# A change to a kernel

A Trainium2 kernel in Tile. Each change is traced through the code before it is run; then its result is given, and at the end why.

## The inputs

From the reference program:

~~~python
D_MODEL = 1024
BATCH = 1
SEQ = 256
DEPTH = 2
N_MIXERS = 2
N_POOL_GROUPS = 4
POOL_GROUP = D_MODEL // N_POOL_GROUPS
POOL_WINDOWS = (2, 4, 8, 16)
N_HEADS = 16
QK_NOPE = 64
QK_ROPE = 32
V_HEAD = 64
Q_LORA = D_MODEL // 4
KV_LORA = D_MODEL // 8
ROPE_THETA = 10000.0
D_FF = 11 * D_MODEL // 4
Q_BLOCK = 128
EPS = 1e-6
N_MOD = 9
N_POOL_LAYERS = (DEPTH + 1) // 2
N_MLA_LAYERS = DEPTH // 2
ATTN_SCALE = (QK_NOPE + QK_ROPE) ** -0.5
kernel_name = "hybrid_pool_mla_macaron_encoder"
_drawn_inputs = setup_inputs
def setup_inputs(seed: int = 0) -> dict:
    key = jax.random.key(seed)
    ks = jax.random.split(key, 20)
    n = jax.random.normal
    f32 = jnp.float32
    return {
        "x": n(ks[0], (BATCH, SEQ, D_MODEL), f32),
        "c": n(ks[1], (BATCH, D_MODEL), f32),
        "ada_w": n(ks[2], (DEPTH, D_MODEL, N_MOD * D_MODEL), f32) * (0.5 * D_MODEL ** -0.5),
        "ada_b": n(ks[3], (DEPTH, N_MOD * D_MODEL), f32) * 0.01,
        "norm_g": 1.0 + 0.05 * n(ks[4], (DEPTH, 6, D_MODEL), f32),
        "ffn_w_in": n(ks[5], (DEPTH, 2, D_MODEL, 2 * D_FF), f32) * D_MODEL ** -0.5,
        "ffn_w_out": n(ks[6], (DEPTH, 2, D_FF, D_MODEL), f32) * D_FF ** -0.5,
        "pool_w": n(ks[7], (N_POOL_LAYERS, N_POOL_GROUPS, POOL_GROUP, POOL_GROUP), f32) * POOL_GROUP ** -0.5,
        "pool_b": n(ks[8], (N_POOL_LAYERS, N_POOL_GROUPS, POOL_GROUP), f32) * 0.01,
        "pool_scale": 1.0 + 0.05 * n(ks[9], (N_POOL_LAYERS, D_MODEL), f32),
        "mla_w_in": n(ks[10], (N_MLA_LAYERS, D_MODEL, Q_LORA + KV_LORA + QK_ROPE), f32) * D_MODEL ** -0.5,
        "mla_q_norm": 1.0 + 0.05 * n(ks[11], (N_MLA_LAYERS, Q_LORA), f32),
        "mla_kv_norm": 1.0 + 0.05 * n(ks[12], (N_MLA_LAYERS, KV_LORA), f32),
        "mla_w_uq": n(ks[13], (N_MLA_LAYERS, Q_LORA, N_HEADS, QK_NOPE + QK_ROPE), f32) * Q_LORA ** -0.5,
        "mla_w_uk": n(ks[14], (N_MLA_LAYERS, KV_LORA, N_HEADS, QK_NOPE), f32) * KV_LORA ** -0.5,
        "mla_w_uv": n(ks[15], (N_MLA_LAYERS, KV_LORA, N_HEADS, V_HEAD), f32) * KV_LORA ** -0.5,
        "mla_w_o": n(ks[16], (N_MLA_LAYERS, N_HEADS * V_HEAD, D_MODEL), f32) * (N_HEADS * V_HEAD) ** -0.5,
    }
def setup_inputs(seed=0):
    import zlib
    import numpy as np
    out = dict(_drawn_inputs(seed))
    spreads = {}
    factors = {'pool_b': 4.215, 'mla_q_norm': 5.6}
    for name, (base, spread) in spreads.items():
        noise = np.random.default_rng([zlib.crc32(name.encode()), seed]).standard_normal(out[name].shape)
        drawn = base * np.exp(spread * noise) if base else spread * noise
        out[name] = __import__('jax').numpy.asarray(drawn.astype(out[name].dtype))
    for name, factor in factors.items():
        out[name] = (out[name] * factor).astype(out[name].dtype)
    return out
~~~

## The kernel

This version passes the check below. Parts that the changes do not touch are left out, as marked.

~~~python
import math
from contextlib import ExitStack
import numpy as np
import concourse.bass as bass
import concourse.tile as tile
from concourse import mybir
from concourse.masks import make_identity
from concourse._compat import with_exitstack
F32 = mybir.dt.float32
F32R = mybir.dt.float32r
AF = mybir.ActivationFunctionType
ALU = mybir.AluOpType
AX = mybir.AxisListType
P = 128
D = 1024
S = 256
NT = S // P
KD = D // P
DFF = 2816
CW = 256
NCH = DFF // CW
NMOD = 9
EPS = 1e-6
HEADS = 16
NG = 4
GW = D // NG
QL = 256
KVL = 128
WIN_COLS = QL + KVL + 64
N_HL = 12
N_RAW = 4
# ... lines 32 to 56 left out
):
    nc = tc.nc
    PSUM = bass.MemoryType.PSUM
    cpool = ctx.enter_context(tc.tile_pool(name="const", bufs=1))
    hlp = ctx.enter_context(tc.tile_pool(name="hl", bufs=N_HL))
    rawp = ctx.enter_context(tc.tile_pool(name="raw", bufs=N_RAW))
    rowp = ctx.enter_context(tc.tile_pool(name="row", bufs=2))
    smallp = ctx.enter_context(tc.tile_pool(name="small", bufs=2))
    statp = ctx.enter_context(tc.tile_pool(name="stat", bufs=4))
    psum = ctx.enter_context(tc.tile_pool(name="psum", bufs=2, space=PSUM))
    def hl_tile(name, dt=F32R):
        return hlp.tile([P, 2048], dt, tag="hl", name=name)
    def raw_tile(name):
        return rawp.tile([P, 2048], F32, tag="raw", name=name)
    def tr_tile(name):
        return psum.tile([P, 512], F32, tag="tr", name=name)
    def acc_tile(t, name):
        return psum.tile([P, 2, 512], F32, tag=f"acc{t}", name=name, bufs=1)
    def hT_tile(t, part, name):
        return rowp.tile([P, KD, P], F32R, tag=f"hT{part}{t}", name=name, bufs=1)
    def split(h, lo, src):
        nc.scalar.copy(h, src)
        nc.vector.tensor_sub(lo, src, h.bitcast(F32))
    def mm3(ps, lh, ll, rh, rl, first, last):
        nc.tensor.matmul(ps, lhsT=lh, rhs=rh, start=first, stop=False)
        nc.tensor.matmul(ps, lhsT=lh, rhs=rl, start=False, stop=False)
        nc.tensor.matmul(ps, lhsT=ll, rhs=rh, start=False, stop=last)
    c_col = cpool.tile([P, KD], F32, name="c_col")
    nc.sync.dma_start(c_col, c_in.rearrange("o (p k) -> p (o k)", k=KD))
    xt = [rowp.tile([P, D], F32, tag=f"x{t}", name=f"x{t}", bufs=1) for t in range(NT)]
    def load_x(t):
        nc.sync.dma_start(xt[t], x_in[0, t * P : (t + 1) * P, :])
    ident = cpool.tile([P, P], F32, name="ident")
    make_identity(nc, ident)
    ones = cpool.tile([P, P], F32, name="ones")
    nc.vector.memset(ones, 1.0)
    mhalf = cpool.tile([P, 1], F32, name="mhalf")
    nc.vector.memset(mhalf, -0.5)
    sc = cpool.tile([P, KD], F32, name="sc")
    nc.scalar.activation(sc, c_col, AF.Silu)
    cols = cpool.tile([P, 96 + 144 + 3], F32, name="cols")
    C_B = 96
    C_Q = 96 + 144
    C_KV = C_Q + 2
    def load_columns(parts, base):
        rows = smallp.tile([P, P], F32, tag="rows", name="rows", bufs=2)
        n = 0
        for ap in parts:
            r = ap.shape[0]
            nc.sync.dma_start(rows[n : n + r, :], ap)
            n += r
        def turn():
            ps = tr_tile("ps_cols")
            nc.tensor.transpose(ps[:, :n], rows[:n, :], ident[:n, :n])
            nc.vector.tensor_copy(cols[:, base : base + n], ps[:, :n])
        return turn
    turn_g = load_columns([norm_g.rearrange("l m (j p) -> (l m j) p", p=P)], 0)
    turn_b = load_columns([ada_b[0:1, :].rearrange("l (r p) -> (l r) p", p=P)], C_B)
    def load_columns_late():
        return load_columns(
            [
                ada_b[1:2, :].rearrange("l (r p) -> (l r) p", p=P),
                mla_q_norm.rearrange("l (r p) -> (l r) p", p=P),
                mla_kv_norm.rearrange("l (r p) -> (l r) p", p=P),
            ],
            C_B + 72,
        )
    class Bulk:
        def __init__(self):
            self.tasks = []
            self.loaded = 0
            self.highs = 0
            self.done = 0
            self.fin = []
            self.after = []
        def add(self, key, load, high, low, st=None):
            self.tasks.append((key, load, high, low, st))
        def index(self, key):
            return next((i for i, t in enumerate(self.tasks) if t[0] == key), -1)
        def raw(self, key):
            assert self.tasks[self.done][0] == key
            self.advance()
            self.done += 1
            self.highs = max(self.highs, self.done)
            return self.tasks[self.done - 1][4][0]
        def advance(self):
            while self.loaded < len(self.tasks) and self.loaded < self.done + N_RAW:
                self.tasks[self.loaded][1]()
                self.loaded += 1
        def high_to(self, i):
            while self.highs <= i:
                if self.tasks[self.highs][2] is not None:
                    self.tasks[self.highs][2]()
                self.highs += 1
        def step(self):
            self.advance()
            self.high_to(self.done)
            self.tasks[self.done][3]()
            self.done += 1
            self.advance()
        def high(self, key):
            i = self.index(key)
            assert i < self.done + N_RAW
            self.advance()
            self.high_to(i)
        def until(self, key):
            i = self.index(key)
            while self.done <= i:
                self.step()
        def soft(self, n):
            while n > 0 and self.done < len(self.tasks) and self.tasks[self.done][0][0] == "ada":
                self.step()
                n -= 1
        def finish_pe(self):
            self.after += [f() for f in self.fin]
            self.fin = []
        def finish(self):
            self.finish_pe()
            for f in self.after:
                f()
            self.after = []
    bulk = Bulk()
    def split_work(name, st, put, width=2048):
        def high():
            h = hl_tile(f"{name}H")
            nc.scalar.copy(h[:, :width], st[0][:, :width])
            st.append(h)
        def low():
            lo = hl_tile(f"{name}L")
            raw, h = st
            nc.vector.tensor_sub(lo[:, :width], raw[:, :width], h[:, :width].bitcast(F32))
            put(h, lo)
        return high, low
    mods = {}
    held = {}
    def ada_vector(layer, m, finish, hold=None, prefetch=None):
        st = {}
        wv = ada_w[layer].rearrange("(p k) n -> p k n", k=KD)
        def load(q):
            def go():
                if q == 1 and prefetch is not None:
                    prefetch()
                raw = raw_tile(f"ada{layer}{m}{q}")
                nc.sync.dma_start(
                    raw.rearrange("p (k n) -> p k n", k=2), wv[:, 2 * q : 2 * q + 2, m * D : (m + 1) * D]
                )
                st[q] = raw
            return go
        def compute(q):
            def go():
                rv = st.pop(q).rearrange("p (k n) -> p k n", k=2)
                if q == 0:
                    st["acc"] = rowp.tile([P, D], F32, tag="acc", name=f"aacc{layer}{m}")
                acc = st["acc"]
                for j in range(2):
                    ada_step(acc, rv[:, j, :], 2 * q + j)
                if q == 3:
                    if hold is None:
                        bulk.fin.append(lambda: finish(acc))
                    else:
                        held[hold] = lambda: finish(acc)
            return go
        return [(("ada", layer, m, q), load(q), None, compute(q)) for q in range(4)]
    def ada_half(layer, m, hf, accs):
        st = {}
        wv = ada_w[layer].rearrange("(p k) n -> p k n", k=KD)
        c0 = m * D + hf * 512
        def load(q):
            def go():
                raw = raw_tile(f"adah{m}{hf}{q}")
                nc.sync.dma_start(
                    raw.rearrange("p (k n) -> p k n", k=4), wv[:, 4 * q : 4 * q + 4, c0 : c0 + 512]
                )
                st[q] = raw
            return go
        def compute(q):
            def go():
                rv = st.pop(q).rearrange("p (k n) -> p k n", k=4)
                if m not in accs:
                    accs[m] = rowp.tile([P, D], F32, tag="acc", name=f"aacc{layer}{m}")
                acc = accs[m][:, hf * 512 : (hf + 1) * 512]
                for j in range(4):
                    ada_step(acc, rv[:, j, :], 4 * q + j)
                if q == 1:
                    bulk.fin.append(lambda: finish_cols(layer, m, range(hf * 4, hf * 4 + 4))(acc))
            return go
        return [(("adah", m, hf, q), load(q), None, compute(q)) for q in range(2)]
    def ada_step(acc, w, k):
        if k == 0:
            nc.vector.tensor_scalar(acc, w, sc[:, 0:1], None, op0=ALU.mult)
        else:
            nc.vector.scalar_tensor_tensor(acc, w, sc[:, k : k + 1], acc, op0=ALU.mult, op1=ALU.add)
    def finish_cols(layer, m, js=range(KD)):
        def go(acc):
            ps = tr_tile(f"ps_mod{layer}{m}")
            j0, n = js[0], len(js)
            for j in js:
                nc.tensor.matmul(
                    ps[:, j : j + 1],
                    lhsT=acc[:, (j - j0) * P : (j - j0 + 1) * P],
                    rhs=ones[:, 0:1],
                    start=True,
                    stop=True,
                )
            if (layer, m) not in mods:
                mods[layer, m] = cpool.tile([P, KD], F32, name=f"mod{layer}{m}")
            col = mods[layer, m][:, j0 : j0 + n]
            b = C_B + layer * 72 + m * KD + j0
            def after():
                nc.vector.tensor_add(col, ps[:, j0 : j0 + n], cols[:, b : b + n])
                if m % 3 == 1:
                    g = (layer * 6 + 2 * (m // 3)) * KD + j0
                    nc.vector.scalar_tensor_tensor(col, col, 1.0, cols[:, g : g + n], op0=ALU.add, op1=ALU.mult)
            return after
        return go
    def shift_scale(layer, sub):
        return ada_vector(layer, 3 * sub, finish_cols(layer, 3 * sub)) + ada_vector(
            layer, 3 * sub + 1, finish_cols(layer, 3 * sub + 1)
        )
    def gate(layer, sub, hold=None):
        m = 3 * sub + 2
        rows = []
        def prefetch():
            for hf in range(2):
                for ap in (
                    ada_b[layer : layer + 1, m * D + hf * 512 : m * D + (hf + 1) * 512],
                    norm_g[layer, 2 * sub + 1 : 2 * sub + 2, hf * 512 : (hf + 1) * 512],
                ):
                    r = rowp.tile([P, 512], F32, tag="bc", name="bc", bufs=4)
                    nc.sync.dma_start(r, ap.to_broadcast([P, 512]))
                    rows.append(r)
        def finish(acc):
            dst = rowp.tile([P, D], F32, tag="G", name=f"G{layer}{sub}", bufs=1)
            mods[layer, m] = dst
            pss = []
            for hf in range(2):
                ps = tr_tile(f"ps_row{layer}{m}{hf}")
                nc.tensor.matmul(ps, lhsT=ones, rhs=acc[:, hf * 512 : (hf + 1) * 512], start=True, stop=True)
                pss.append(ps)
            def after():
                for hf in range(2):
                    sl = slice(hf * 512, (hf + 1) * 512)
                    nc.vector.tensor_add(dst[:, sl], pss[hf], rows[2 * hf])
                    nc.vector.scalar_tensor_tensor(
                        dst[:, sl], dst[:, sl], 1.0, rows[2 * hf + 1], op0=ALU.add, op1=ALU.mult
                    )
            return after
        return ada_vector(layer, m, finish, hold, prefetch)
    def rstd(ss, k):
        ms = statp.tile([P, 1], F32, tag="ms", name="ms")
        nc.vector.scalar_tensor_tensor(ms, ss[:, 0:1], float(k * EPS), ss[:, 1:2], op0=ALU.add, op1=ALU.add)
        r = statp.tile([P, 1], F32, tag="r", name="r")
        nc.gpsimd.tensor_tensor(r, ms, mhalf, op=ALU.pow)
        return r
    def sumsq_half(ss, src, hf, scale):
        junk = rowp.tile([P, 512], F32, tag="junk", name="junk", bufs=1)
        nc.scalar.activation(
            junk, src[:, hf * 512 : (hf + 1) * 512], AF.Square, scale=scale, accum_out=ss[:, hf : hf + 1]
        )
    def post_norm(t, y, weight):
        ss = statp.tile([P, 2], F32, tag="ss", name="ss")
        for hf in range(2):
            sumsq_half(ss, y, hf, (1.0 / 32.0) / weight)
        return rstd(ss, 1.0 / (weight * weight))
    def post_add(t, y, r, G, last=False):
        tmp = rowp.tile([P, D], F32, tag="xr", name=f"tmp{t}")
        s2 = None if last else statp.tile([P, 2], F32, tag="ss", name="s2")
        for hf in range(2):
            sl = slice(hf * 512, (hf + 1) * 512)
            nc.vector.scalar_tensor_tensor(tmp[:, sl], y[:, sl], r, G[:, sl], op0=ALU.mult, op1=ALU.mult)
            nc.vector.tensor_add(xt[t][:, sl], xt[t][:, sl], tmp[:, sl])
            if last:
                nc.sync.dma_start(out[0, t * P : (t + 1) * P, sl], xt[t][:, sl])
            else:
                sumsq_half(s2, xt[t], hf, 1.0 / 32.0)
        return s2
    def post(t, y, weight, G, last=False):
        return post_add(t, y, post_norm(t, y, weight), G, last)
    def pre_xr(t, s2):
        r = rstd(s2, 1.0)
        xr = rowp.tile([P, D], F32, tag="xr", name=f"xr{t}")
        nc.scalar.activation(xr[:, 0:512], xt[t][:, 0:512], AF.Copy, scale=r)
        nc.vector.tensor_scalar(xr[:, 512:1024], xt[t][:, 512:1024], r, None, op0=ALU.mult)
        return xr
    def pre_half(t, hf, xr, hT, layer, sub, on_act):
        A, B = mods[layer, 3 * sub + 1], mods[layer, 3 * sub]
        hh, hl = hT
        ps = tr_tile(f"ps_h{t}{hf}")
        pv = ps.rearrange("p (j q) -> p j q", j=4)
        for j in range(4):
            kk = hf * 4 + j
            nc.tensor.transpose(pv[:, j, :], xr[:, kk * P : (kk + 1) * P], ident)
        h = rowp.tile([P, 512], F32, tag="hs", name=f"hs{t}{hf}", bufs=4)
        hv = h.rearrange("p (j q) -> p j q", j=4)
        bsl = slice(hf * 4, hf * 4 + 4)
        if on_act:
            for j in range(4):
                kk = hf * 4 + j
                nc.scalar.activation(
                    hv[:, j, :], pv[:, j, :], AF.Identity, bias=B[:, kk : kk + 1], scale=A[:, kk : kk + 1]
                )
        else:
            nc.vector.tensor_mul(hv, pv, A[:, bsl].unsqueeze(2).to_broadcast([P, 4, P]))
            nc.vector.tensor_add(hv, hv, B[:, bsl].unsqueeze(2).to_broadcast([P, 4, P]))
        def high():
            if on_act:
                nc.vector.tensor_copy(hh[:, bsl, :], hv)
            else:
                nc.scalar.copy(hh[:, bsl, :], hv)
        def low():
            nc.vector.tensor_sub(hl[:, bsl, :], hv, hh[:, bsl, :].bitcast(F32))
        return high, low, h
    def new_hT(t):
        return hT_tile(t, "H", f"hTH{t}"), hT_tile(t, "L", f"hTL{t}")
    def pre(t, xr, layer, sub):
        hT = new_hT(t)
        h0, l0, _ = pre_half(t, 0, xr, hT, layer, sub, True)
        h1, l1, _ = pre_half(t, 1, xr, hT, layer, sub, False)
        h0()
        h1()
        l0()
        l1()
        return hT
    def acc2d(a):
        return a.rearrange("p h n -> p (h n)")
    class FFN:
        def __init__(self, layer, fi):
            self.layer, self.fi = layer, fi
            self.wi, self.wo = {}, {}
            self.acc = {}
            self.st = {}
        def task_in(self, c, q):
            wi = ffn_w_in[self.layer, self.fi].rearrange("(k p) (u n) -> p k u n", p=P, u=2)
            st = []
            def load():
                raw = raw_tile(f"wi{c}{q}")
                rv = raw.rearrange("p (k u n) -> p k u n", k=4, u=2)
                for u in range(2):
                    nc.sync.dma_start(rv[:, :, u, :], wi[:, 4 * q : 4 * q + 4, u, c * CW : (c + 1) * CW])
                st.append(raw)
            def put(h, lo):
                self.wi[c, q] = (h.rearrange("p (k n) -> p k n", k=4), lo.rearrange("p (k n) -> p k n", k=4))
            return (("wi", self.layer, self.fi, c, q), load, *split_work(f"wi{c}{q}", st, put), st)
        def task_out(self, c):
            wo = ffn_w_out[self.layer, self.fi].rearrange("(a p) d -> p a d", p=P)
            st = []
            def load():
                raw = raw_tile(f"wo{c}")
                nc.sync.dma_start(raw.rearrange("p (a d) -> p a d", a=2), wo[:, 2 * c : 2 * c + 2, :])
                st.append(raw)
            def put(h, lo):
                self.wo[c] = (h.rearrange("p (a d) -> p a d", a=2), lo.rearrange("p (a d) -> p a d", a=2))
            return (("wo", self.layer, self.fi, c), load, *split_work(f"wo{c}", st, put))
        def plan(self, ada, first_chunk=0):
            ada = list(ada)
            slots = list(range(max(1, first_chunk - 1), NCH - 1))
            per = {c: len(ada) * (i + 1) // len(slots) - len(ada) * i // len(slots) for i, c in enumerate(slots)}
            seq = []
            take = lambda n: [ada.pop(0) for _ in range(min(n, len(ada)))]
            for c in range(first_chunk, NCH):
                if c == 2:
                    seq += [self.task_out(1)]
                seq += [self.task_in(c, 0), self.task_in(c, 1)]
                n = per.get(c - 1, 0)
                seq += take(n // 2)
                if c > 0 and c != 2:
                    seq += [self.task_out(c - 1)]
                seq += take(n - n // 2)
            seq += take(len(ada)) + [self.task_out(NCH - 1)]
            for t in seq:
                bulk.add(*t)
        def need_in(self, c, q):
            bulk.until(("wi", self.layer, self.fi, c, q))
        def high_in(self, c, q):
            bulk.high(("wi", self.layer, self.fi, c, q))
        def high_out(self, c):
            bulk.high(("wo", self.layer, self.fi, c))
        def need_out(self, c):
            bulk.until(("wo", self.layer, self.fi, c))
        def mm_in(self, ps, c, t, hT, ks):
            hh, hl = hT
            for k in ks:
                wh, wl = self.wi[c, k // 4]
                mm3(ps, hh[:, k, :], hl[:, k, :], wh[:, k % 4, :], wl[:, k % 4, :], k == 0, k == KD - 1)
        def act(self, ps, c, t):
            sil = smallp.tile([P, CW], F32, tag="sil", name=f"sil{c}{t}")
            nc.scalar.activation(sil, ps[:, 0:CW], AF.Silu)
            g = smallp.tile([P, CW], F32, tag="g", name=f"g{c}{t}")
            nc.vector.tensor_mul(g, ps[:, CW : 2 * CW], sil)
            self.st[c, t] = g
        def inn(self, c, t, hT):
            ps = psum.tile([P, 512], F32, tag="in", name=f"in{c}{t}")
            self.mm_in(ps, c, t, hT, range(KD))
            return ps
        def tr(self, c, t):
            g = self.st[c, t]
            ps = tr_tile(f"ps_g{c}{t}")
            for a in range(2):
                nc.tensor.transpose(ps[:, a * P : (a + 1) * P], g[:, a * P : (a + 1) * P], ident)
            gh = smallp.tile([P, 2, P], F32R, tag="gH", name=f"gH{c}{t}", bufs=3)
            gl = smallp.tile([P, 2, P], F32R, tag="gL", name=f"gL{c}{t}", bufs=3)
            split(gh, gl, ps[:, 0 : 2 * P].rearrange("p (a q) -> p a q", a=2))
            self.st[c, t] = (gh, gl)
        def outt(self, c, t):
            if t not in self.acc:
                self.acc[t] = acc_tile(t, f"acc{t}")
            acc = self.acc[t]
            gh, gl = self.st.pop((c, t))
            wh, wl = self.wo[c]
            for a in range(2):
                first, last = c == 0 and a == 0, c == NCH - 1 and a == 1
                for lhs, rhs, f, l in ((gh, wh, first, False), (gh, wl, False, False), (gl, wh, False, last)):
                    for hf in range(2):
                        nc.tensor.matmul(
                            acc[:, hf, :],
                            lhsT=lhs[:, a, :],
                            rhs=rhs[:, a, hf * 512 : (hf + 1) * 512],
                            start=f,
                            stop=l,
                        )
        def head(self, hT0, chain1):
            c1 = chain1()
            self.need_in(0, 1)
            ps = self.inn(0, 0, hT0)
            self.need_in(1, 0)
            next(c1)
            self.need_in(1, 1)
            self.high_out(0)
            self.act(ps, 0, 0)
            next(c1)
            self.need_out(0)
            next(c1)
            ps = self.inn(1, 0, hT0)
            self.tr(0, 0)
            hT1 = next(c1)
            self.act(ps, 1, 0)
            self.outt(0, 0)
            self.tr(1, 0)
            ps = self.inn(0, 1, hT1)
            self.need_out(1)
            self.act(ps, 0, 1)
            self.outt(1, 0)
            ps = self.inn(1, 1, hT1)
            self.need_in(2, 1)
            self.tr(0, 1)
            self.act(ps, 1, 1)
            self.outt(0, 1)
            self.pend_tr, self.pend_out = [(1, 1)], []
            return hT1
        def head_first(self, hT, h0, halves):
            pss = {}
            for c in range(3):
                raw = bulk.raw(("wi", self.layer, self.fi, c, 0)).rearrange("p (k n) -> p k n", k=4)
                if c > 0:
                    a = acc_tile(c - 1, f"first{c}")
                for t in range(NT):
                    pss[c, t] = psum.tile([P, 512], F32, tag="in", name=f"in0{t}") if c == 0 else a[:, t, :]
                    for k in range(4):
                        nc.tensor.matmul(
                            pss[c, t], lhsT=h0[t][:, k * P : (k + 1) * P], rhs=raw[:, k, :], start=k == 0, stop=False
                        )
                next(halves)
            def rest(c, t):
                self.need_in(c, 1)
                if c < 2:
                    self.high_in(c + 1, 1)
                if c == 0:
                    hh, hl = hT[t]
                    wh, wl = self.wi[0, 1]
                    for lh, w in ((hh, wh), (hl, wh), (hh, wl)):
                        for k in range(4, KD):
                            nc.tensor.matmul(
                                pss[c, t], lhsT=lh[:, k, :], rhs=w[:, k % 4, :], start=False,
                                stop=lh is hh and w is wl and k == KD - 1,
                            )
                else:
                    self.mm_in(pss[c, t], c, t, hT[t], range(4, KD))
                self.act(pss[c, t], c, t)
            rest(0, 0)
            rest(0, 1)
            rest(1, 0)
            self.tr(0, 0)
            rest(1, 1)
            self.tr(0, 1)
            self.need_out(0)
            rest(2, 0)
            self.tr(1, 0)
            self.outt(0, 0)
            self.tr(1, 1)
            rest(2, 1)
            self.need_out(1)
            self.outt(1, 0)
            self.tr(2, 0)
            self.outt(0, 1)
            self.need_in(3, 1)
            self.outt(1, 1)
            self.pend_tr, self.pend_out = [(2, 1)], [(2, 0)]
        def unit(self, c, t, hT):
            ps = self.inn(c, t, hT)
            if t == 0:
                self.need_in(c + 1, 1)
                bulk.soft(1)
            else:
                self.need_out(c)
                bulk.soft(1)
            self.act(ps, c, t)
            self.tr(*self.pend_tr[0])
            self.pend_out.append(self.pend_tr.pop(0))
            self.pend_tr.append((c, t))
            if len(self.pend_out) > 1:
                self.outt(*self.pend_out.pop(0))
            bulk.finish()
        def body(self, c0, hT):
            for c in range(c0, NCH - 2):
                for t in range(NT):
                    self.unit(c, t, hT[t])
        def tail(self, hT, post0, pre0, after, next_weights):
            c9, c10 = NCH - 2, NCH - 1
            self.unit(c9, 0, hT[0])
            self.need_out(c9)
            self.unit(c10, 0, hT[0])
            while len(self.pend_out) > 1:
                self.outt(*self.pend_out.pop(0))
            ps = self.inn(c9, 1, hT[1])
            self.need_out(c10)
            self.tr(c10, 0)
            self.act(ps, c9, 1)
            bulk.finish()
            self.outt(c9, 0)
            self.outt(c10, 0)
# ... lines 587 to 589 left out
            s2 = post0(self.acc[0])
            self.act(ps, c10, 1)
            self.outt(c9, 1)
            xr = after(s2)
            self.tr(c10, 1)
            res = pre0(xr)
            self.outt(c10, 1)
            return res
    pool_st = {}
    def pool_task():
        st = []
        def load():
            raw = raw_tile("pw")
            nc.sync.dma_start(
                raw.rearrange("p (k n) -> p k n", n=GW), pool_w[0].rearrange("g (a p) n -> p (g a) n", p=P)
            )
            st.append(raw)
        def put(h, lo):
            pool_st["w"] = (h.rearrange("p (k n) -> p k n", k=KD), lo.rearrange("p (k n) -> p k n", k=KD))
        bulk.add(("pw",), load, *split_work("pw", st, put))
    def pool_consts():
        mx = hl_tile("mix", F32)
        nc.sync.dma_start(mx.rearrange("p (a n) -> p a n", a=NT), mix.rearrange("(a p) n -> p a n", p=P))
        bs = hl_tile("poolbs", F32)
        nc.sync.dma_start(bs[0:1, 0:D], pool_b[0:1].rearrange("l g n -> l (g n)"))
        nc.sync.dma_start(bs[:, D : 2 * D], pool_scale[0:1, :].to_broadcast([P, D]))
        pool_st.update(mix=mx.rearrange("p (a g n) -> p a g n", a=NT, g=NG), bs=bs, z=hl_tile("poolz", F32))
    def pool_map(t, hT):
        hh, hl = hT
        wh, wl = pool_st["w"]
        z = pool_st["z"][:, t * D : (t + 1) * D]
        for hf in range(2):
            ps = psum.tile([P, 512], F32, tag="in", name=f"z{t}{hf}")
# ... lines 623 to 634 left out
    def pool_bias(t):
        acc = acc_tile(t, f"accp{t}")
        for hf in range(2):
            nc.tensor.matmul(
                acc[:, hf, :],
                lhsT=ones[0:1, :],
                rhs=pool_st["bs"][0:1, hf * 512 : (hf + 1) * 512],
                start=True,
                stop=False,
            )
        return acc
    def pool_mix(acc, t, tt):
        for g in range(NG):
            nc.tensor.matmul(
                acc[:, g // 2, (g % 2) * GW : (g % 2 + 1) * GW],
                lhsT=pool_st["mix"][:, tt, g, t * P : (t + 1) * P],
                rhs=pool_st["z"][:, tt * D + g * GW : tt * D + (g + 1) * GW],
                start=False,
                stop=tt == NT - 1 and g % 2 == 1,
            )
    def pool_scale_rows(t, acc):
        if "y" not in pool_st:
            pool_st["y"] = hl_tile("pooly", F32)
        y = pool_st["y"][:, t * D : (t + 1) * D]
        av = acc2d(acc)
        for hf in range(2):
            sl = slice(hf * 512, (hf + 1) * 512)
            nc.vector.tensor_mul(y[:, sl], av[:, sl], pool_st["bs"][:, D + hf * 512 : D + (hf + 1) * 512])
        return y
    mla = {}
    def mla_tasks():
        wv = mla_w_in.rearrange("(k p) n -> p k n", p=P)
        n_in = 4 * WIN_COLS
        def add(key, fill, width, put):
            st = []
            def load():
                raw = raw_tile(key)
                fill(raw)
                st.append(raw)
            bulk.add((key,), load, *split_work(key, st, put, width))
# ... lines 675 to 689 left out
        def fill_ukv(raw):
            nc.sync.dma_start(raw[:, 0:1024], mla_w_uk)
            nc.sync.dma_start(raw[:, 1024:2048], mla_w_uv)
# ... lines 693 to 712 left out
    def mla_consts():
        mla["qtab"] = cpool.tile([P, 2, S], F32, name="qtab_sb")
        mla["ktab"] = cpool.tile([P, NT, 64], F32, name="ktab_sb")
        nc.sync.dma_start(mla["qtab"], qtab)
        nc.sync.dma_start(mla["ktab"], ktab)
    def mla_latents(t, hT):
        hh, hl = hT
        ps = psum.tile([P, 512], F32, tag="in", name=f"lat{t}")
        for k in range(KD):
            wh, wl = mla["win", k // 4]
            mm3(ps[:, :WIN_COLS], hh[:, k, :], hl[:, k, :], wh[:, k % 4, :], wl[:, k % 4, :], k == 0, k == KD - 1)
        return lambda: mla_latents_norm(t, ps)
    def mla_latents_norm(t, ps):
        junk = rowp.tile([P, 512], F32, tag="junk", name="junk", bufs=1)
        ss = statp.tile([P, 2], F32, tag="ss", name="ss")
        nc.scalar.activation(junk[:, :QL], ps[:, :QL], AF.Square, scale=QL**-0.5, accum_out=ss[:, 0:1])
        nc.scalar.activation(junk[:, :KVL], ps[:, QL : QL + KVL], AF.Square, scale=KVL**-0.5, accum_out=ss[:, 1:2])
        cn = rowp.tile([P, 512], F32, tag="hs", name=f"cn{t}", bufs=4)
        kr = statp.tile([P, 64], F32, tag="kr", name="kr", bufs=2)
# ... lines 732 to 737 left out
        ms = statp.tile([P, 2], F32, tag="ms2", name="ms2")
        nc.vector.tensor_scalar(ms, ss, EPS, None, op0=ALU.add)
        r = statp.tile([P, 2], F32, tag="r2", name="r2")
# ... lines 741 to 744 left out
    def mla_latT(t, cn):
# ... lines 746 to 756 left out
        cs = rowp.tile([P, 512], F32, tag="hs", name=f"cs{t}", bufs=4)
# ... lines 758 to 766 left out
    def mla_values(t):
# ... lines 768 to 770 left out
        v = rowp.tile([P, D], F32, tag=f"hTH{t}", name=f"v{t}", bufs=1)
        for hf in range(2):
            sl = slice(hf * 512, (hf + 1) * 512)
            wsl = slice(1024 + hf * 512, 1024 + (hf + 1) * 512)
            ps = psum.tile([P, 512], F32, tag="in", name=f"v{t}{hf}")
# ... lines 776 to 781 left out
    def mla_heads(during):
# ... lines 783 to 794 left out
        st = {}
        LATE = HEADS - 3
        def pe_k(h):
            pr = h // 2
            ps = tr_tile(f"ps_k{pr}")
            wsl = slice(pr * P, (pr + 1) * P)
            mm3(ps[:, :S], uh[:, wsl], ul[:, wsl], ckh, ckl, True, True)
            st["k", pr] = ps
        def k_split(h):
            pr, s = h // 2, (h // 2) % 2
            ps = st.pop(("k", pr))
            for o in range(2):
                b = slice(o * 64, o * 64 + 64)
                split(kt[b, s, o, 0, :], kt[b, s, o, 1, :], ps[b, :S])
        def pe_q(h):
            ps = tr_tile(f"ps_q{h}")
            wsl = slice(h * P, (h + 1) * P)
            for k in range(2):
                wh, wl = mla["uq", k]
                mm3(ps[:, :S], wh[:, wsl], wl[:, wsl], cqh[:, k, :], cql[:, k, :], k == 0, k == 1)
            st["q", h] = ps
        def q_mod(h):
            qm = smallp.tile([P, S], F32, tag="g", name=f"qm{h}")
            nc.vector.tensor_mul(qm, st["q", h][:, :S], mla["qtab"][:, h % 2, :])
            st["q", h] = qm
        def q_high(h):
            qh = smallp.tile([P, S], F32R, tag="gH", name=f"qh{h}", bufs=3)
            nc.scalar.copy(qh, st["q", h])
            st["qh", h] = qh
        def q_low(h):
            ql = smallp.tile([P, S], F32R, tag="gL", name=f"ql{h}", bufs=3)
            nc.vector.tensor_sub(ql, st["q", h], st["qh", h].bitcast(F32))
            st["q", h] = (st.pop(("qh", h)), ql)
        def pe_s(h):
            s = (h // 2) % 2
            qh, ql = st.pop(("q", h))
            ps = psum.tile([P, 512], F32, tag="in", name=f"s{h}")
            for t in range(NT):
                ts = slice(t * P, (t + 1) * P)
                mm3(
                    ps[:, t * S : (t + 1) * S], qh[:, ts], ql[:, ts], kt[:, s, h % 2, 0, :], kt[:, s, h % 2, 1, :],
                    True, True,
                )
            st["s", h] = ps
        def s_max(h):
            nm = statp.tile([P, 2], F32, tag="nm", name=f"nm{h}")
            nc.vector.reduce_max(nm, st["s", h].rearrange("p (t k) -> p t k", t=2), axis=AX.X, negate=True)
            st["nm", h] = nm
        def s_exp(h):
            ps, nm = st.pop(("s", h)), st.pop(("nm", h))
            p = rowp.tile([P, 512], F32, tag="bc", name=f"p{h}", bufs=4)
            sm = statp.tile([P, 2], F32, tag="sm", name=f"sm{h}")
            for t in range(NT):
                nc.scalar.activation(
                    p[:, t * S : (t + 1) * S], ps[:, t * S : (t + 1) * S], AF.Exp, bias=nm[:, t : t + 1],
                    accum_out=sm[:, t : t + 1],
                )
            st["p", h] = (p, sm)
        def p_norm(h):
            p, sm = st["p", h]
            rs = statp.tile([P, 2], F32, tag="rs", name=f"rs{h}")
            nc.vector.reciprocal(rs, sm)
            nc.scalar.activation(p[:, 0:S], p[:, 0:S], AF.Copy, scale=rs[:, 0:1])
            nc.vector.tensor_scalar(p[:, S : 2 * S], p[:, S : 2 * S], rs[:, 1:2], None, op0=ALU.mult)
            st["p", h] = p
        def pe_pt(h):
            p = st.pop(("p", h))
            ps = accA[:, h % 2, :] if h < LATE else tr_tile(f"pt{h}")
            pv = ps.rearrange("p (k q) -> p k q", k=2)
            for kk in range(2):
                for t in range(NT):
                    nc.tensor.transpose(
                        pv[:, kk, t * P : (t + 1) * P], p[:, t * S + kk * P : t * S + (kk + 1) * P], ident
                    )
            st["pt", h] = ps
        def pt_copy(h):
            pT = rowp.tile([P, 2, S], F32, tag="xr", name=f"pT{h}")
            nc.scalar.copy(pT, st.pop(("pt", h)).rearrange("p (k q) -> p k q", k=2))
            st["pT", h] = pT
        def pe_pv(h):
            pT = st.pop(("pT", h))
            pr = h // 2
            ps = accB[:, h % 2, 0:S] if h < LATE else psum.tile([P, 512], F32, tag="in", name=f"pv{h}")[:, 0:S]
            for kk in range(2):
                nc.tensor.matmul(
                    ps, lhsT=mla["v", kk][:, pr * P : (pr + 1) * P], rhs=pT[:, kk, :], start=kk == 0, stop=kk == 1
                )
            st["o", h] = ps
        def o_high(h):
            b = slice((h % 2) * 64, (h % 2) * 64 + 64)
            nc.scalar.copy(oTh[b, h // 2, :], st["o", h][b, :])
        def o_low(h):
            b = slice((h % 2) * 64, (h % 2) * 64 + 64)
            nc.vector.tensor_sub(oTl[b, h // 2, :], st.pop(("o", h))[b, :], oTh[b, h // 2, :].bitcast(F32))
        def on(i, lag, f):
            if 0 <= i - lag < HEADS:
                f(i - lag)
        for i in range(HEADS + 5):
            even = lambda f: (lambda h: f(h) if h % 2 == 0 else None)
            on(i, 2, p_norm)
            on(i, 1, q_low)
# ... lines 896 to 909 left out
    def mla_out(t):
# ... lines 911 to 913 left out
        for j in range(KD):
            wh, wl = mla["wo", j // 2]
            for lhs, rhs, f, l in (
                (oTh, wh, j == 0, False),
                (oTh, wl, False, False),
                (oTl, wh, False, j == KD - 1),
            ):
                for hf in range(2):
                    nc.tensor.matmul(
                        acc[:, hf, :],
                        lhsT=lhs[:, j, ts],
                        rhs=rhs[:, j % 2, hf * 512 : (hf + 1) * 512],
                        start=f,
                        stop=l,
                    )
        return acc
    f0, f2, f3, f5 = FFN(0, 0), FFN(0, 1), FFN(1, 0), FFN(1, 1)
    nop = lambda *a: None
    accs = {}
    first = ada_half(0, 0, 0, accs) + ada_half(0, 1, 0, accs)
    first[2] = (*first[2][:1], lambda go=first[2][1]: (go(), load_x(0)), *first[2][2:])
    h01, h11 = ada_half(0, 0, 1, accs), ada_half(0, 1, 1, accs)
    w00 = f0.task_in(0, 0)
    first += [(w00[0], lambda go=w00[1]: (go(), load_x(1)), *w00[2:])]
    first += [h01[0], f0.task_in(1, 0), h01[1], f0.task_in(2, 0), *h11]
    first += [f0.task_in(c, 1) for c in range(3)] + [f0.task_out(0), f0.task_out(1)]
    for t_ in first:
        bulk.add(*t_)
    f0.plan(shift_scale(0, 1) + gate(0, 0) + shift_scale(0, 2) + gate(0, 1, hold="pool"), first_chunk=3)
    pool_task()
    f2.plan(gate(0, 2) + shift_scale(1, 0) + shift_scale(1, 1))
    f3.plan(gate(1, 0) + shift_scale(1, 2) + gate(1, 1, hold="mla"))
    mla_tasks()
    f5.plan(gate(1, 2))
    def first_rstd(t):
        s2 = statp.tile([P, 2], F32, tag="ss", name="s2")
        for hf in range(2):
            sumsq_half(s2, xt[t], hf, 1.0 / 32.0)
        return s2
    def chain1_of(y, weight, G, layer, sub):
        def gen():
            r = post_norm(1, y, weight)
            yield
            s2 = post_add(1, y, r, G)
            yield
            xr = pre_xr(1, s2)
            yield
            yield pre(1, xr, layer, sub)
        return gen
    def ffn(f, hT0, chain1, layer, sub, nlayer, nsub, next_weights):
        hT1 = f.head(hT0, chain1)
        f.body(2, [hT0, hT1])
        return ffn_tail(f, [hT0, hT1], layer, sub, nlayer, nsub, next_weights)
    def ffn_tail(f, hT, layer, sub, nlayer, nsub, next_weights):
        G = lambda: mods[layer, 3 * sub + 2]
        return f.tail(
            hT,
            lambda acc: post(0, acc2d(acc), 0.5, G()),
            lambda xr: pre(0, xr, nlayer, nsub),
            lambda s2: pre_xr(0, s2),
            next_weights,
        )
    bulk.until(("adah", 0, 0, 1))
    turn_g()
    turn_b()
    bulk.finish_pe()
    bulk.until(("adah", 1, 0, 0))
    s20 = first_rstd(0)
    xr0 = pre_xr(0, s20)
    bulk.until(("adah", 1, 0, 1))
    s21 = first_rstd(1)
    xr1 = pre_xr(1, s21)
    bulk.finish()
    hT = [new_hT(0), new_hT(1)]
    parts = [pre_half(t, 0, xr, hT[t], 0, 0, t == 1) for t, xr in enumerate((xr0, xr1))]
    def first_halves():
        bulk.until(("adah", 0, 1, 0))
        for high, low, _ in parts:
            high()
            low()
        yield
        bulk.until(("adah", 0, 1, 1))
        bulk.finish_pe()
        yield
        bulk.until(("adah", 1, 1, 1))
        bulk.finish()
        late = [pre_half(t, 1, xr, hT[t], 0, 0, t == 0) for t, xr in enumerate((xr0, xr1))]
        f0.high_in(0, 1)
        for high, _, _ in late:
            high()
        for _, low, _ in late:
            low()
        yield
    f0.head_first(hT, [p[2] for p in parts], first_halves())
    turn_late = load_columns_late()
    f0.unit(3, 0, hT[0])
    f0.unit(3, 1, hT[1])
    turn_late()
    f0.body(4, hT)
    def to_pool():
        bulk.until(("pw",))
    hT0 = ffn_tail(f0, hT, 0, 0, 0, 1, to_pool)
    pool_consts()
    s2 = post(1, acc2d(f0.acc[1]), 0.5, mods[0, 2])
    pool_map(0, hT0)
    accp0 = pool_bias(0)
    pool_mix(accp0, 0, 0)
    held["pool"]()()
    xr = pre_xr(1, s2)
    hT1 = pre(1, xr, 0, 1)
    accp1 = pool_bias(1)
    pool_mix(accp1, 1, 0)
    f2.need_in(0, 1)
    pool_map(1, hT1)
    pool_mix(accp0, 0, 1)
    pool_mix(accp1, 1, 1)
    y0 = pool_scale_rows(0, accp0)
    s2 = post(0, y0, 1.0, mods[0, 5])
    xr = pre_xr(0, s2)
    hT0 = pre(0, xr, 0, 2)
    y1 = pool_scale_rows(1, accp1)
    def next_f3():
        f3.need_in(0, 1)
    hT0 = ffn(f2, hT0, chain1_of(y1, 1.0, mods[0, 5], 0, 2), 0, 2, 1, 0, next_f3)
    def next_mla():
        bulk.until(("mwi1",))
        mla_consts()
# ... lines 1041 to 1045 left out
    held["mla"]()()
    xr = pre_xr(1, s2)
    cn0 = cn0()
    hT1 = pre(1, xr, 1, 1)
    mla_latT(0, cn0)
    cn1 = mla_latents(1, hT1)
# ... lines 1052 to 1056 left out
    def during(i):
        if i == 1:
            bulk.until(("mwo0",))
        elif i == HEADS:
            bulk.until(("mwo1",))
        elif i == HEADS + 1:
            bulk.until(("mwo2",))
        elif i == HEADS + 2:
            bulk.until(("mwo3",))
    mla_heads(during)
    acc0 = mla_out(0)
    r = post_norm(0, acc2d(acc0), 1.0)
    f5.need_in(0, 0)
    s2 = post_add(0, acc2d(acc0), r, mods[1, 5])
    xr = pre_xr(0, s2)
    f5.need_in(0, 1)
    acc1 = mla_out(1)
# ... lines 1074 to 1100 left out
_INS = [
# ... lines 1102 to 1105 left out
def kernel(**inputs):
# ... lines 1107 to 1111 left out
    wi = host["mla_w_in"][0]
# ... lines 1113 to 1124 left out
    for name in _INS:
        a = np.ascontiguousarray(host[name])
        arrays[f"in_{name}_dram"] = a
        args.append(
            nc.dram_tensor(f"in_{name}_dram", a.shape, mybir.dt.from_np(a.dtype), kind="ExternalInput").ap()
        )
    args.append(nc.dram_tensor("out_0_dram", (1, S, D), F32, kind="ExternalOutput").ap())
# ... lines 1132 to 1136 left out
~~~

## The check

Each version is built for the chip and then run in the instruction-level simulator with its race detector on. The run must end, and the outputs must be finite and agree with the reference within bounds. A version can fail by a data race, a semaphore race, a deadlock, NaN or inf, wrong values, a read of memory that it has not written, or a refusal by the build. The simulator fills memory that was never written with NaN and refuses most reads of bytes that still belong to an earlier tile. Tile gives a tile its slot at its first write; tiles of one tag take their slots in the order in which the code first writes them, while other ready work may be reordered; a deadlock over slots is found when the kernel is built. The race detector takes semaphore waits and drains, with what follows from them, as order. Queue order serves between TensorE's matmuls and transposes, except in the row-tile case below; on another engine it does not order a compute instruction's write after an earlier compute instruction's read, whatever the distance. It also counts as data races, when nothing orders them, two engines on one PSUM bank and 32-partition quadrant, reads included; two matmuls from different row tiles of one tiling mode into one bank and quadrant; and two Pool instructions in which different Q7 cores both read or both write the same 16 partitions, the cores being counted from each operand's start partition. A wait on an engine's compute instruction covers its earlier compute instructions. Most reads of SBUF or PSUM bytes last written under another tensor's name are refused, padding included.

## Change 1, to the kernel above

~~~diff
--- before.py
+++ after.py
@@ -129,18 +129,15 @@
             self.done = 0
             self.fin = []
             self.after = []
-        def add(self, key, load, high, low, st=None):
-            self.tasks.append((key, load, high, low, st))
+        def add(self, key, load, high, low):
+            self.tasks.append((key, load, high, low))
         def index(self, key):
             return next((i for i, t in enumerate(self.tasks) if t[0] == key), -1)
-        def raw(self, key):
-            assert self.tasks[self.done][0] == key
-            self.advance()
-            self.done += 1
-            self.highs = max(self.highs, self.done)
-            return self.tasks[self.done - 1][4][0]
         def advance(self):
-            while self.loaded < len(self.tasks) and self.loaded < self.done + N_RAW:
+            while self.loaded < len(self.tasks):
+                out = sum(t[3] is not None for t in self.tasks[self.done : self.loaded])
+                if out >= N_RAW:
+                    break
                 self.tasks[self.loaded][1]()
                 self.loaded += 1
         def high_to(self, i):
@@ -151,13 +148,14 @@
         def step(self):
             self.advance()
             self.high_to(self.done)
-            self.tasks[self.done][3]()
+            if self.tasks[self.done][3] is not None:
+                self.tasks[self.done][3]()
             self.done += 1
             self.advance()
         def high(self, key):
             i = self.index(key)
-            assert i < self.done + N_RAW
             self.advance()
+            assert i < self.loaded
             self.high_to(i)
         def until(self, key):
             i = self.index(key)
@@ -338,14 +336,16 @@
         nc.scalar.activation(xr[:, 0:512], xt[t][:, 0:512], AF.Copy, scale=r)
         nc.vector.tensor_scalar(xr[:, 512:1024], xt[t][:, 512:1024], r, None, op0=ALU.mult)
         return xr
-    def pre_half(t, hf, xr, hT, layer, sub, on_act):
+    def turn_half(t, hf, xr):
+        ps = tr_tile(f"ps_h{t}{hf}")
+        for j in range(4):
+            kk = hf * 4 + j
+            nc.tensor.transpose(ps[:, j * P : (j + 1) * P], xr[:, kk * P : (kk + 1) * P], ident)
+        return ps
+    def mod_half(t, hf, ps, hT, layer, sub, on_act):
         A, B = mods[layer, 3 * sub + 1], mods[layer, 3 * sub]
         hh, hl = hT
-        ps = tr_tile(f"ps_h{t}{hf}")
         pv = ps.rearrange("p (j q) -> p j q", j=4)
-        for j in range(4):
-            kk = hf * 4 + j
-            nc.tensor.transpose(pv[:, j, :], xr[:, kk * P : (kk + 1) * P], ident)
         h = rowp.tile([P, 512], F32, tag="hs", name=f"hs{t}{hf}", bufs=4)
         hv = h.rearrange("p (j q) -> p j q", j=4)
         bsl = slice(hf * 4, hf * 4 + 4)
@@ -370,8 +370,8 @@
         return hT_tile(t, "H", f"hTH{t}"), hT_tile(t, "L", f"hTL{t}")
     def pre(t, xr, layer, sub):
         hT = new_hT(t)
-        h0, l0, _ = pre_half(t, 0, xr, hT, layer, sub, True)
-        h1, l1, _ = pre_half(t, 1, xr, hT, layer, sub, False)
+        h0, l0, _ = mod_half(t, 0, turn_half(t, 0, xr), hT, layer, sub, True)
+        h1, l1, _ = mod_half(t, 1, turn_half(t, 1, xr), hT, layer, sub, False)
         h0()
         h1()
         l0()
@@ -385,18 +385,26 @@
             self.wi, self.wo = {}, {}
             self.acc = {}
             self.st = {}
+        def load_in(self, raw, c, q):
+            wi = ffn_w_in[self.layer, self.fi].rearrange("(k p) (u n) -> p k u n", p=P, u=2)
+            rv = raw.rearrange("p (k u n) -> p k u n", k=4, u=2)
+            for u in range(2):
+                nc.sync.dma_start(rv[:, :, u, :], wi[:, 4 * q : 4 * q + 4, u, c * CW : (c + 1) * CW])
         def task_in(self, c, q):
-            wi = ffn_w_in[self.layer, self.fi].rearrange("(k p) (u n) -> p k u n", p=P, u=2)
             st = []
             def load():
                 raw = raw_tile(f"wi{c}{q}")
-                rv = raw.rearrange("p (k u n) -> p k u n", k=4, u=2)
-                for u in range(2):
-                    nc.sync.dma_start(rv[:, :, u, :], wi[:, 4 * q : 4 * q + 4, u, c * CW : (c + 1) * CW])
+                self.load_in(raw, c, q)
                 st.append(raw)
             def put(h, lo):
                 self.wi[c, q] = (h.rearrange("p (k n) -> p k n", k=4), lo.rearrange("p (k n) -> p k n", k=4))
-            return (("wi", self.layer, self.fi, c, q), load, *split_work(f"wi{c}{q}", st, put), st)
+            return (("wi", self.layer, self.fi, c, q), load, *split_work(f"wi{c}{q}", st, put))
+        def task_in_whole(self, c, q):
+            def load():
+                raw = hl_tile(f"wi{c}{q}", F32)
+                self.load_in(raw, c, q)
+                self.wi[c, q] = raw.rearrange("p (k n) -> p k n", k=4)
+            return (("wi", self.layer, self.fi, c, q), load, None, None)
         def task_out(self, c):
             wo = ffn_w_out[self.layer, self.fi].rearrange("(a p) d -> p a d", p=P)
             st = []
@@ -506,20 +514,17 @@
         def head_first(self, hT, h0, halves):
             pss = {}
             for c in range(3):
-                raw = bulk.raw(("wi", self.layer, self.fi, c, 0)).rearrange("p (k n) -> p k n", k=4)
                 if c > 0:
                     a = acc_tile(c - 1, f"first{c}")
                 for t in range(NT):
                     pss[c, t] = psum.tile([P, 512], F32, tag="in", name=f"in0{t}") if c == 0 else a[:, t, :]
                     for k in range(4):
                         nc.tensor.matmul(
-                            pss[c, t], lhsT=h0[t][:, k * P : (k + 1) * P], rhs=raw[:, k, :], start=k == 0, stop=False
+                            pss[c, t], lhsT=h0[t][:, k * P : (k + 1) * P], rhs=self.wi[c, 0][:, k, :],
+                            start=k == 0, stop=False,
                         )
-                next(halves)
+                    next(halves)
             def rest(c, t):
-                self.need_in(c, 1)
-                if c < 2:
-                    self.high_in(c + 1, 1)
                 if c == 0:
                     hh, hl = hT[t]
                     wh, wl = self.wi[0, 1]
@@ -531,24 +536,33 @@
                             )
                 else:
                     self.mm_in(pss[c, t], c, t, hT[t], range(4, KD))
-                self.act(pss[c, t], c, t)
+            self.need_in(0, 1)
             rest(0, 0)
+            self.need_in(1, 1)
+            self.act(pss[0, 0], 0, 0)
             rest(0, 1)
+            self.act(pss[0, 1], 0, 1)
+            self.need_in(2, 1)
             rest(1, 0)
             self.tr(0, 0)
+            self.act(pss[1, 0], 1, 0)
+            self.need_out(0)
             rest(1, 1)
             self.tr(0, 1)
-            self.need_out(0)
+            self.act(pss[1, 1], 1, 1)
             rest(2, 0)
             self.tr(1, 0)
+            self.act(pss[2, 0], 2, 0)
+            self.need_out(1)
             self.outt(0, 0)
             self.tr(1, 1)
             rest(2, 1)
-            self.need_out(1)
+            self.act(pss[2, 1], 2, 1)
+            self.need_in(3, 0)
             self.outt(1, 0)
             self.tr(2, 0)
+            self.need_in(3, 1)
             self.outt(0, 1)
-            self.need_in(3, 1)
             self.outt(1, 1)
             self.pend_tr, self.pend_out = [(2, 1)], [(2, 0)]
         def unit(self, c, t, hT):
@@ -931,11 +945,12 @@
     nop = lambda *a: None
     accs = {}
     first = ada_half(0, 0, 0, accs) + ada_half(0, 1, 0, accs)
-    first[2] = (*first[2][:1], lambda go=first[2][1]: (go(), load_x(0)), *first[2][2:])
+    with_load = lambda t, f: (t[0], lambda: (t[1](), f()), *t[2:])
+    first[2] = with_load(first[2], lambda: load_x(0))
+    first[3] = with_load(first[3], lambda: load_x(1))
     h01, h11 = ada_half(0, 0, 1, accs), ada_half(0, 1, 1, accs)
-    w00 = f0.task_in(0, 0)
-    first += [(w00[0], lambda go=w00[1]: (go(), load_x(1)), *w00[2:])]
-    first += [h01[0], f0.task_in(1, 0), h01[1], f0.task_in(2, 0), *h11]
+    w0 = [f0.task_in_whole(c, 0) for c in range(3)]
+    first += [w0[0], h01[0], w0[1], h01[1], w0[2], *h11]
     first += [f0.task_in(c, 1) for c in range(3)] + [f0.task_out(0), f0.task_out(1)]
     for t_ in first:
         bulk.add(*t_)
@@ -983,26 +998,32 @@
     bulk.until(("adah", 1, 0, 1))
     s21 = first_rstd(1)
     xr1 = pre_xr(1, s21)
+    hT = [new_hT(0), new_hT(1)]
+    turned = [turn_half(t, 0, xr) for t, xr in enumerate((xr0, xr1))]
     bulk.finish()
-    hT = [new_hT(0), new_hT(1)]
-    parts = [pre_half(t, 0, xr, hT[t], 0, 0, t == 1) for t, xr in enumerate((xr0, xr1))]
+    parts = [mod_half(t, 0, ps, hT[t], 0, 0, t == 1) for t, ps in enumerate(turned)]
     def first_halves():
         bulk.until(("adah", 0, 1, 0))
+        yield
         for high, low, _ in parts:
             high()
             low()
+        yield
         yield
         bulk.until(("adah", 0, 1, 1))
         bulk.finish_pe()
         yield
         bulk.until(("adah", 1, 1, 1))
+        f0.high_in(0, 1)
+        late = [turn_half(t, 1, xr) for t, xr in enumerate((xr0, xr1))]
+        late = [lambda t=t, ps=ps: mod_half(t, 1, ps, hT[t], 0, 0, t == 0) for t, ps in enumerate(late)]
         bulk.finish()
-        late = [pre_half(t, 1, xr, hT[t], 0, 0, t == 0) for t, xr in enumerate((xr0, xr1))]
-        f0.high_in(0, 1)
+        late = [f() for f in late]
         for high, _, _ in late:
             high()
         for _, low, _ in late:
             low()
+        yield
         yield
     f0.head_first(hT, [p[2] for p in parts], first_halves())
     turn_late = load_columns_late()
~~~

### Trace

1. The hunks, in order.
   - `Bulk`: `add` loses `st` and `raw()` is removed. `advance` counts only tasks with a `low` against `N_RAW`, `step` tolerates a missing `low`, and `high` asserts `i < self.loaded`.
   - `pre_half` becomes `turn_half` (transposes into a "tr" PSUM tile) and `mod_half` (reads that tile, applies A and B). `pre` calls them in pairs.
   - `FFN`: `load_in` is factored out, and `task_in_whole` loads F32 weights into an "hl" slot instead of "raw".
   - `head_first`: `rhs=self.wi[c, 0][:, k, :]`, `next(halves)` once per (c, t), and the `need_*` and `act` calls are reordered.
   - Task list: `with_load` attaches `load_x(0)` and `load_x(1)` to tasks 2 and 3, and `w0` holds three whole tasks.
   - Main flow: both first-half `turn_half` calls move before `bulk.finish()`. In `first_halves` both late `turn_half` calls move before its last `bulk.finish()`.

2. Are the whole weights loaded before `head_first` reads `self.wi[c, 0]`? Task order is: 0..3 ada halves (0,0,0), (0,0,1), (1,0,0), (1,0,1); 4 = w0[0]; 5 = h01[0]; 6 = w0[1]; 7 = h01[1]; 8 = w0[2]; 9, 10 = h11; 11..13 = `task_in(c, 1)`; 14, 15 = `task_out`. With `done` = 0, `advance` stops at loaded = 4, since four tasks have a `low`. After task 3, `done` = 4. The loop then loads 4 (not counted), 5, 6, 7, 8, 9, 10, where the count reaches 4 and loaded = 11. Keys (0,0), (1,0) and (2,0) of `self.wi` are therefore set in Python before `head_first`.

3. Does the raw ring stay within 4 slots? A `low` task holds its raw tile until its compute, and at most four such tasks lie between `done` and `loaded`. The whole tasks take three of twelve "hl" slots of [P, 2048] four-byte elements, the same shape as the others. Their last readers are the `head_first` matmuls, which need nothing from later "hl" tiles. This closes on `tag="hl"` with `N_HL = 12`.

4. Does the generator have enough yields? `head_first` calls `next` 3 × 2 = 6 times. `first_halves` yields once after task 5, once after the highs and lows, once more bare, once after `finish_pe`, and twice at the end: six. No StopIteration occurs. `f0.high_in(0, 1)` has index 11. After `until(("adah", 1, 1, 1))`, `done` = 11 and `loaded` is at least 12, so the assertion holds.

5. Do the new matmul operands keep legal types? `h0[t]` is an F32 "hs" tile and `raw` from `hl_tile(..., F32)` is F32, the pairing the removed `raw_tile` had. The viewed shape is `"p (k n) -> p k n", k=4`, so each k gives 512 columns, one bank. This is in order.

6. Next is "tr" PSUM traffic. The pool is `tc.tile_pool(name="psum", bufs=2, space=PSUM)` and `tr_tile` gives no other `bufs`, so "tr" has two slots of one 2 KiB bank. The rest of PSUM is also spoken for: "in" 2 banks, acc0 2, acc1 2, tr 2, all 8 banks of a partition as the Trainium skill's page on PSUM counts them.

7. List the first writes of "tr" tiles in code order from the start. `turn_g()` gives ps_cols and `turn_b()` gives a second ps_cols, each released by its own `tensor_copy`. `bulk.finish_pe()` after task 1 runs `finish_cols(0, 0, range(0, 4))`, giving ps_mod00, and its `after` is only stored. Then come `until(("adah", 1, 0, 0))` and `until(("adah", 1, 0, 1))`. The latter's compute with q == 1 executes `bulk.fin.append(...)` for m = 1, and issues no matmul. Then the new lines run:
   `turned = [turn_half(t, 0, xr) for t, xr in enumerate((xr0, xr1))]`
   giving ps_h00 and ps_h10. Then `bulk.finish()` calls `finish_pe`, which creates ps_mod01 for m = 1, and only afterwards runs both `after` functions. The order is ps_cols, ps_cols, ps_mod00, ps_h00, ps_h10, ps_mod01.

8. Can ps_h10 get a slot while ps_mod00 is held? ps_mod00's reader is `nc.vector.tensor_add(col, ps[:, j0 : j0 + n], cols[...])`, which needs only ps_mod00's matmuls and `cols`. It stands later in the code, but it is ready VectorE work that may move ahead of blocked writes. So ps_mod00 can be released, leaving ps_h00 and ps_h10 on the two slots.

9. Can ps_mod01 then get one? It needs the release of ps_h00 or ps_h10, and release waits for every accessor.
   - ps_h00: t = 0, `on_act` is `t == 1`, so False. The reader is `nc.vector.tensor_mul(hv, pv, A[:, bsl]...)`.
   - ps_h10: t = 1, `on_act` True. The readers are `nc.scalar.activation(..., bias=B[:, kk : kk + 1], scale=A[:, kk : kk + 1])`.
   
   In both, `A = mods[layer, 3 * sub + 1]` is `mods[0, 1]`, columns 0..3.

10. Who writes `mods[0, 1]` columns 0..3? Only the `after` of `finish_cols(0, 1, range(0, 4))`: `nc.vector.tensor_add(col, ps[...], ...)` followed by the `m % 3 == 1` update. Its `ps` is ps_mod01. The cycle is: ps_mod01 waits for a slot of ps_h00 or ps_h10; their release waits for reads that use A; A waits for ps_mod01. No member can be moved ahead of the others, because each edge is a data dependence or a slot.

11. Could another order escape? ps_mod01 would have to be first written before ps_h10, but tiles of one tag are first written in code order, and `bulk.finish()` stands after `turned`. No earlier `finish_pe` can run the m = 1 entry, since `until` and `step` never touch `fin`. In the earlier code `bulk.finish()` came first, so ps_mod01 took its slot before the transposes took theirs. That guarantee left with the move.

12. Does the same shape recur? In `first_halves`, `bulk.finish_pe()` creates the second-half tile for m = 0 and stores its `after`. Then `late = [turn_half(t, 1, xr) ...]` takes two slots, and `bulk.finish()` asks for the m = 1 second-half tile. The deferred `mod_half(t, 1, ...)` reads A columns 4..7, which come from that tile. It is a second cycle of the same kind, met later.

13. Remaining places: `pre` calls `turn_half` and `mod_half` pairwise, with A and B already produced, so its tiles drain. In `head_first`, the reordered `act` calls follow the matmuls that fill `pss`, and `tr(0, 0)` follows `act(pss[0, 0], 0, 0)`. The left-out parts of `tail` and the MLA code do not touch the cycle.

14. Weighing: the only fault found is the slot cycle on "tr" in steps 7 to 10. It holds on every schedule and is met in the first modulation, before any numeric result. The build should find it while allocating slots. The forecast is a deadlock over the two "tr" slots among ps_h00, ps_h10 and ps_mod01.

Verdict before the run: it deadlocks (chance of passing: 3 in 100).

### Result

The version deadlocked.

~~~text
DeadlockException: Deadlock detected!
Tile ps_mod01_193 (needed by I-194, InstMatmult from kernel.py::252) is waiting for a slot of tag 'tr' of pool 'psum' (bufs=2); all of that tag's slots are held by ps_h00_183, ps_h10_188.
Tile wi01_219 (needed by I-220, InstDMACopy from kernel.py::392) is waiting for a slot of tag 'raw' of pool 'raw' (bufs=4); all of that tag's slots are held by adah010_116, adah011_125, adah110_147, adah111_165.
If the tiles on a line above must be live at the same time, raise bufs= for their tag or give some of them another tag.
  line 1153, in kernel: with _tile.TileContext(nc) as tc, tc.manual_schedule():
~~~

## Trying a fix

Steps 7 to 10 found this fault. Tile ps_mod01_193 waits for tag 'tr' (bufs=2), held by ps_h00_183 and ps_h10_188. Step 12's second cycle needs the same cure. The second line, wi01_219 behind four adah tiles of tag 'raw' (bufs=4), is likely only backed-up work.

~~~diff
--- before.py
+++ after.py
@@ -1000,4 +1000,5 @@
     xr1 = pre_xr(1, s21)
     hT = [new_hT(0), new_hT(1)]
+    bulk.finish_pe()
     turned = [turn_half(t, 0, xr) for t, xr in enumerate((xr0, xr1))]
     bulk.finish()
@@ -1016,4 +1017,5 @@
         bulk.until(("adah", 1, 1, 1))
         f0.high_in(0, 1)
+        bulk.finish_pe()
         late = [turn_half(t, 1, xr) for t, xr in enumerate((xr0, xr1))]
         late = [lambda t=t, ps=ps: mod_half(t, 1, ps, hT[t], 0, 0, t == 0) for t, ps in enumerate(late)]
~~~

In each half the m = 0 and m = 1 column tiles now take their "tr" slots before the two turned tiles. Their stored vector work needs no turned tile, so it frees both slots, and the modulations then find A and B written. The later bulk.finish() finds fin empty and only runs the stored work. No tile is added. The remaining risk is a fault hidden so far in the reordered head_first or its "hl" slots; a recount of the "hl", "g" and "gH" tiles shows none. Chance of passing: 88 in 100.

The patched version passed the check.

The run confirms that with both hunks no "tr" deadlock is left and the values hold; nothing was run on a chip. It tests neither hunk alone, so the second cycle is not proven. The patch cures the fault. It gives up the place of the transposes ahead of the m = 1 column matmuls; they still stand before the stored vector work, though their slots now wait for it.

## Why change 1 failed

The rule that decides the case comes from the check's description: tiles of one tag take their slots in the order in which the code first writes them. Where the reader of a tile needs a second operand that is made through another tile of the same tag, that other tile must therefore still find a slot. In the kernel before the change, `bulk.finish()` preceded every `pre_half`, so the tile through which the columns of A that its reads need are made took its slot before its transposes took a slot.

On a chip. The build stops while the instructions are being ordered, so no program exists and nothing reaches a chip.

The trace in hindsight. The forecast was right. Steps 9 and 10 decided it.

False steps:
- Step 2, "The loop then loads 4 (not counted), 5, 6, 7, 8, 9, 10": `advance` also runs after each earlier step. Tasks 4 and 5 load after task 0, 6 and 7 after task 1, 8 and 9 after task 2; only 10 is left after task 3. The end state, loaded = 11, holds.
- Step 11, "`until` and `step` never touch `fin`": `step` runs computes that call `bulk.fin.append`. The conclusion stands, as no `finish_pe` lies between.
- Step 14, "the only fault found": step 12 had found a second cycle.

To carry over. When a change moves the first write of a tile, in PSUM or SBUF, ahead of the work that produces its reader's other operand, list the tag's first writes in code order and check that the producer's own tile of that tag can still get one of the `bufs` slots.
